# Final normalisation tail: gain product computed ahead of the row scale, into a separate output buffer

A Trainium2 kernel in raw Bass, reviewed for correctness before it was run.

## The reference

~~~python
import math
import jax, jax.numpy as jnp
from jax import lax
import numpy as np
D_MODEL = 1024
BATCH = 1
SEQ = 128
DEPTH = 2
DEC_BATCH = 1
DEC_SEQ = 512
PAST_LEN = 256
GRID_W = 64
Q_BLOCK = 128
ROPE_THETA = 10000.0
EPS = 1e-6
N_MOD = 6
HEAD_DIM = 64
MIX_W = D_MODEL
MLA_HEADS = 6
MLA_NOPE = 32
MLA_ROPE = 32
MLA_V = 64
KV_RANK = 128
GQA_HEADS = 6
GQA_KV_HEADS = 2
GQA_GROUP = GQA_HEADS // GQA_KV_HEADS
DIFF_HEADS = 4
DIFF_QK = 32
DIFF_V = 64
MLA_W = MLA_HEADS * MLA_V
GQA_W = GQA_HEADS * HEAD_DIM
DIFF_W = DIFF_HEADS * DIFF_V
IN_SIZES = (MLA_HEADS * (MLA_NOPE + MLA_ROPE), KV_RANK, MLA_ROPE,
            GQA_HEADS * HEAD_DIM, GQA_KV_HEADS * HEAD_DIM, GQA_KV_HEADS * HEAD_DIM,
            DIFF_HEADS * 2 * DIFF_QK, DIFF_HEADS * 2 * DIFF_QK, DIFF_HEADS * DIFF_V)
IN_COLS = sum(IN_SIZES)
N_GROUPS = 4
EXPERTS_PER_GROUP = 4
N_EXPERTS = N_GROUPS * EXPERTS_PER_GROUP
TOP_K = 2
D_FF_EXPERT = 256
kernel_name = 'hybrid_diffusion_prefix_trunk_step'
def rms_norm(x, g):
    xf = x.astype(jnp.float32)
    y = xf * lax.rsqrt(jnp.mean(xf * xf, axis=-1, keepdims=True) + EPS)
    return (y * g.astype(jnp.float32)).astype(x.dtype)
def axial_rope(n_tokens, rot_dim):
    rows = n_tokens // GRID_W
    row = jnp.repeat(jnp.arange(rows, dtype=jnp.float32), GRID_W)
    col = jnp.tile(jnp.arange(GRID_W, dtype=jnp.float32), rows)
    quarter = rot_dim // 4
    inv = ROPE_THETA ** (-jnp.arange(quarter, dtype=jnp.float32) / quarter)
    ang = jnp.concatenate([row[:, None] * inv, col[:, None] * inv], axis=-1)
    return jnp.cos(ang), jnp.sin(ang)
def apply_rope(x, cos, sin):
    half = x.shape[-1] // 2
    shape = (cos.shape[0],) + (1,) * (x.ndim - 3) + (half,)
    cos = cos.reshape(shape).astype(x.dtype)
    sin = sin.reshape(shape).astype(x.dtype)
    x1, x2 = x[..., :half], x[..., half:]
    return jnp.concatenate([x1 * cos - x2 * sin, x1 * sin + x2 * cos], axis=-1)
def attend(q, k, v):
    B, Sq, KH, G, dk = q.shape
    dv = v.shape[-1]
    nb = Sq // Q_BLOCK
    scale = dk ** -0.5
    qb = jnp.moveaxis(q.reshape(B, nb, Q_BLOCK, KH, G, dk), 1, 0)
    def one(qblk):
        s = jnp.einsum('bqhgd,bkhd->bhgqk', qblk, k).astype(jnp.float32) * scale
        p = jax.nn.softmax(s, axis=-1)
        return jnp.einsum('bhgqk,bkhe->bqhge', p.astype(v.dtype), v)
    o = lax.map(one, qb)
    return jnp.moveaxis(o, 0, 1).reshape(B, Sq, KH, G, dv)
def split_cols(z):
    out, start = [], 0
    for size in IN_SIZES:
        out.append(z[..., start:start + size])
        start += size
    return out
def token_tensors(h, w_in, kv_g, qn_g, kn_g, rope):
    B, S, _ = h.shape
    z = jnp.einsum('bsd,de->bse', h, w_in)
    pa, pckv, pkr, pqg, pkg, pvg, pqd, pkd, pvd = split_cols(z)
    q_a = pa.reshape(B, S, MLA_HEADS, MLA_NOPE + MLA_ROPE)
    ckv = rms_norm(pckv, kv_g)
    k_rope = pkr
    q_g = rms_norm(pqg.reshape(B, S, GQA_KV_HEADS, GQA_GROUP, HEAD_DIM), qn_g)
    k_g = rms_norm(pkg.reshape(B, S, GQA_KV_HEADS, HEAD_DIM), kn_g)
    v_g = pvg.reshape(B, S, GQA_KV_HEADS, HEAD_DIM)
    q_d = pqd.reshape(B, S, DIFF_HEADS, 2, DIFF_QK)
    k_d = pkd.reshape(B, S, DIFF_HEADS, 2, DIFF_QK)
    v_d = pvd.reshape(B, S, DIFF_HEADS, DIFF_V)
    if rope is not None:
        (c32, s32), (c64, s64) = rope
        q_a = jnp.concatenate([q_a[..., :MLA_NOPE], apply_rope(q_a[..., MLA_NOPE:], c32, s32)], axis=-1)
        k_rope = apply_rope(k_rope, c32, s32)
        q_g = apply_rope(q_g, c64, s64)
        k_g = apply_rope(k_g, c64, s64)
        q_d = apply_rope(q_d, c32, s32)
        k_d = apply_rope(k_d, c32, s32)
    return (q_a, q_g, q_d), (ckv, k_rope, k_g, v_g, k_d, v_d)
def mix(qs, kvs, w_uk, w_uv, lam_p, diff_g, lam_init, w_out):
    q_a, q_g, q_d = qs
    ckv, k_rope, k_g, v_g, k_d, v_d = kvs
    B, S = q_a.shape[:2]
    Sk = ckv.shape[1]
    k_nope = jnp.einsum('bkr,rhd->bkhd', ckv, w_uk)
    v_a = jnp.einsum('bkr,rhe->bkhe', ckv, w_uv)
    k_a = jnp.concatenate([k_nope, jnp.broadcast_to(k_rope[:, :, None, :], (B, Sk, MLA_HEADS, MLA_ROPE))], axis=-1)
    o_a = attend(q_a[:, :, :, None, :], k_a, v_a).reshape(B, S, MLA_W)
    o_g = attend(q_g, k_g, v_g).reshape(B, S, GQA_W)
    lp = lam_p.astype(jnp.float32)
    lam = jnp.exp(jnp.sum(lp[0] * lp[1])) - jnp.exp(jnp.sum(lp[2] * lp[3])) + lam_init
    o1 = attend(q_d[:, :, :, 0:1, :], k_d[:, :, :, 0], v_d)[:, :, :, 0]
    o2 = attend(q_d[:, :, :, 1:2, :], k_d[:, :, :, 1], v_d)[:, :, :, 0]
    o_d = rms_norm(o1.astype(jnp.float32) - lam * o2.astype(jnp.float32), diff_g) * (1.0 - lam_init)
    o_d = o_d.astype(o1.dtype).reshape(B, S, DIFF_W)
    o = jnp.concatenate([o_a, o_g, o_d], axis=-1)
    return jnp.einsum('bse,ed->bsd', o, w_out)
def hier_moe(h, w_grp, b_grp, w_rtr, b_rtr, w_gate, w_up, w_down):
    B, S, D = h.shape
    t = h.reshape(B * S, D)
    T = t.shape[0]
    g_prob = jax.nn.softmax((t @ w_grp + b_grp).astype(jnp.float32), axis=-1)
    g_top, g_idx = lax.top_k(g_prob, 1)
    e_logits = (t @ w_rtr + b_rtr).astype(jnp.float32).reshape(T, N_GROUPS, EXPERTS_PER_GROUP)
    e_sel = jnp.take_along_axis(e_logits, jnp.broadcast_to(g_idx[:, :, None], (T, 1, EXPERTS_PER_GROUP)), axis=1)[:, 0]
    e_top, e_idx = lax.top_k(jax.nn.softmax(e_sel, axis=-1), TOP_K)
    e_top = e_top / jnp.sum(e_top, axis=-1, keepdims=True)
    expert_id = g_idx * EXPERTS_PER_GROUP + e_idx
    weights = g_top * e_top
    gates = jnp.sum(jax.nn.one_hot(expert_id, N_EXPERTS, dtype=jnp.float32) * weights[..., None], axis=1)
    a = jnp.einsum('td,edf->tef', t, w_gate)
    u = jnp.einsum('td,edf->tef', t, w_up)
    hid = jax.nn.silu(a) * u * gates.astype(t.dtype)[..., None]
    y = jnp.einsum('tef,efd->td', hid, w_down)
    return y.reshape(B, S, D)
def block(x, cond, i, rope, ctx_kv, p):
    (norm1_g, norm2_g, w_mod, b_mod, w_in, kv_g, w_uk, w_uv, qn_g, kn_g, diff_lambda, diff_g, w_out,
     w_grp, b_grp, w_rtr, b_rtr, w_gate, w_up, w_down) = p
    mod = (jnp.einsum('bd,de->be', jax.nn.silu(cond), w_mod[i]) + b_mod[i]).reshape(cond.shape[0], N_MOD, D_MODEL)[:, :, None, :]
    shift1, scale1, gate1, shift2, scale2, gate2 = (mod[:, j] for j in range(N_MOD))
    h = rms_norm(x, norm1_g[i]) * (1 + scale1) + shift1
    qs, kv = token_tensors(h, w_in[i], kv_g[i], qn_g[i], kn_g[i], rope)
    if ctx_kv is None:
        kv_read = kv
    else:
        kv_read = tuple(jnp.concatenate([cached, own], axis=1) for cached, own in zip(ctx_kv, kv))
    lam_init = 0.8 - 0.6 * math.exp(-0.3 * i)
    x = x + gate1 * mix(qs, kv_read, w_uk[i], w_uv[i], diff_lambda[i], diff_g[i], lam_init, w_out[i])
    h = rms_norm(x, norm2_g[i]) * (1 + scale2) + shift2
    x = x + gate2 * hier_moe(h, w_grp[i], b_grp[i], w_rtr[i], b_rtr[i], w_gate[i], w_up[i], w_down[i])
    return x, kv
def setup_inputs(seed: int = 0) -> dict:
    key = jax.random.key(seed)
    ks = jax.random.split(key, 32)
    n = lambda k, shape, s=1.0: jax.random.normal(k, shape, jnp.float32) * s
    D = D_MODEL
    return {
        'x_prompt': n(ks[0], (BATCH, SEQ, D)),
        'x_sample': n(ks[1], (DEC_BATCH, DEC_SEQ, D)),
        'c': n(ks[2], (DEC_BATCH, D)),
        'cache_mla_ckv': n(ks[3], (DEC_BATCH, DEPTH, PAST_LEN, KV_RANK)),
        'cache_mla_krope': n(ks[4], (DEC_BATCH, DEPTH, PAST_LEN, MLA_ROPE)),
        'cache_gqa_k': n(ks[5], (DEC_BATCH, DEPTH, PAST_LEN, GQA_KV_HEADS, HEAD_DIM)),
        'cache_gqa_v': n(ks[6], (DEC_BATCH, DEPTH, PAST_LEN, GQA_KV_HEADS, HEAD_DIM)),
        'cache_diff_k': n(ks[7], (DEC_BATCH, DEPTH, PAST_LEN, DIFF_HEADS, 2, DIFF_QK)),
        'cache_diff_v': n(ks[8], (DEC_BATCH, DEPTH, PAST_LEN, DIFF_HEADS, DIFF_V)),
        'c_ctx': n(ks[9], (D,)),
        'norm1_g': 1.0 + n(ks[10], (DEPTH, D), 0.1),
        'norm2_g': 1.0 + n(ks[11], (DEPTH, D), 0.1),
        'w_mod': n(ks[12], (DEPTH, D, N_MOD * D), D ** -0.5),
        'b_mod': n(ks[13], (DEPTH, N_MOD * D), 0.02),
        'w_in': n(ks[14], (DEPTH, D, IN_COLS), D ** -0.5),
        'mla_kv_norm_g': 1.0 + n(ks[15], (DEPTH, KV_RANK), 0.1),
        'mla_w_uk': n(ks[16], (DEPTH, KV_RANK, MLA_HEADS, MLA_NOPE), KV_RANK ** -0.5),
        'mla_w_uv': n(ks[17], (DEPTH, KV_RANK, MLA_HEADS, MLA_V), KV_RANK ** -0.5),
        'gqa_q_norm_g': 1.0 + n(ks[18], (DEPTH, HEAD_DIM), 0.1),
        'gqa_k_norm_g': 1.0 + n(ks[19], (DEPTH, HEAD_DIM), 0.1),
        'diff_lambda': n(ks[20], (DEPTH, 4, DIFF_QK), 0.1),
        'diff_norm_g': 1.0 + n(ks[21], (DEPTH, DIFF_V), 0.1),
        'w_out': n(ks[22], (DEPTH, MIX_W, D), MIX_W ** -0.5),
        'moe_w_group': n(ks[23], (DEPTH, D, N_GROUPS), D ** -0.5),
        'moe_b_group': n(ks[24], (DEPTH, N_GROUPS), 0.01),
        'moe_w_router': n(ks[25], (DEPTH, D, N_EXPERTS), D ** -0.5),
        'moe_b_router': n(ks[26], (DEPTH, N_EXPERTS), 0.01),
        'moe_w_gate': n(ks[27], (DEPTH, N_EXPERTS, D, D_FF_EXPERT), D ** -0.5),
        'moe_w_up': n(ks[28], (DEPTH, N_EXPERTS, D, D_FF_EXPERT), D ** -0.5),
        'moe_w_down': n(ks[29], (DEPTH, N_EXPERTS, D_FF_EXPERT, D), D_FF_EXPERT ** -0.5),
        'final_norm_g': 1.0 + n(ks[30], (D,), 0.1),
    }
def reference(x_prompt, x_sample, c, cache_mla_ckv, cache_mla_krope, cache_gqa_k, cache_gqa_v,
              cache_diff_k, cache_diff_v, c_ctx, norm1_g, norm2_g, w_mod, b_mod, w_in,
              mla_kv_norm_g, mla_w_uk, mla_w_uv, gqa_q_norm_g, gqa_k_norm_g, diff_lambda, diff_norm_g,
              w_out, moe_w_group, moe_b_group, moe_w_router, moe_b_router, moe_w_gate, moe_w_up,
              moe_w_down, final_norm_g):
    p = (norm1_g, norm2_g, w_mod, b_mod, w_in, mla_kv_norm_g, mla_w_uk, mla_w_uv, gqa_q_norm_g,
         gqa_k_norm_g, diff_lambda, diff_norm_g, w_out, moe_w_group, moe_b_group, moe_w_router,
         moe_b_router, moe_w_gate, moe_w_up, moe_w_down)
    x = x_prompt
    ctx_states = []
    for i in range(DEPTH):
        x, kv = block(x, c_ctx[None, :], i, None, None, p)
        ctx_states.append(kv)
    y_prompt = rms_norm(x, final_norm_g)
    new_mla_ckv = jnp.stack([s[0] for s in ctx_states], axis=1)
    new_mla_krope = jnp.stack([s[1] for s in ctx_states], axis=1)
    new_gqa_k = jnp.stack([s[2] for s in ctx_states], axis=1)
    new_gqa_v = jnp.stack([s[3] for s in ctx_states], axis=1)
    new_diff_k = jnp.stack([s[4] for s in ctx_states], axis=1)
    new_diff_v = jnp.stack([s[5] for s in ctx_states], axis=1)
    n_lat = x_sample.shape[1]
    rope = (axial_rope(n_lat, MLA_ROPE), axial_rope(n_lat, HEAD_DIM))
    caches = (cache_mla_ckv, cache_mla_krope, cache_gqa_k, cache_gqa_v, cache_diff_k, cache_diff_v)
    x = x_sample
    for i in range(DEPTH):
        ctx_kv = tuple(cch[:, i] for cch in caches)
        x, _ = block(x, c, i, rope, ctx_kv, p)
    y_sample = rms_norm(x, final_norm_g)
    return (y_prompt, y_sample, new_mla_ckv, new_mla_krope, new_gqa_k, new_gqa_v, new_diff_k, new_diff_v)
_drawn_inputs = setup_inputs
def setup_inputs(seed=0):
    import zlib
    import numpy as np
    out = dict(_drawn_inputs(seed))
    spreads = {}
    factors = {'gqa_q_norm_g': 5.699, 'moe_b_group': 4.474, 'moe_b_router': 3.398}
    for name, (base, spread) in spreads.items():
        noise = np.random.default_rng([zlib.crc32(name.encode()), seed]).standard_normal(out[name].shape)
        drawn = base * np.exp(spread * noise) if base else spread * noise
        out[name] = __import__('jax').numpy.asarray(drawn.astype(out[name].dtype))
    for name, factor in factors.items():
        out[name] = (out[name] * factor).astype(out[name].dtype)
    return out
~~~

## The kernel before

This version passed the check below.

Parts that the change does not touch are left out, as marked.

~~~python
from contextlib import ExitStack, nullcontext
import numpy as np
import concourse.bass as bass
from concourse import mybir
F32 = mybir.dt.float32
I32 = mybir.dt.int32
BF16 = mybir.dt.bfloat16
ALU = mybir.AluOpType
ACT = mybir.ActivationFunctionType
AX = mybir.AxisListType
P = 128
D = 1024
KC = D // P
DEPTH = 2
T_CTX, T_LAT, PAST = 128, 512, 256
NT = (T_CTX + T_LAT) // P
EPS = 1e-6
GRID_W = 64
ROPE_THETA = 10000.0
RANK = 128
HM, HG, GKV, GJ, HD = 6, 6, 2, 3, 4
FF = 256
NE, NGRP, EPG = 16, 4, 4
BLK = [(0, 512), (512, 928), (928, 1440), (1440, 1952)]
N_PAIR = 2 * NT * P
HALF = P // 2
N_ET = ((N_PAIR + NE * HALF) // HALF - 1 + 1) // 2
N_HALF = 2 * N_ET
C_MAX = NT * P // HALF
MIN_ET = -(-N_PAIR // P)
EI_RING, EI_ARENA, EI_FORM, EI_LAST, EI_DONE = (N_ET * k for k in range(5))
EI_USED = EI_DONE + NE
N_SMALL_IN = 20
N_SMALL_FIRST = 12
N_SMALL_KEYS = 9
NU = 2 + NT
KCOL = [0, 128, 768, 256, 384, 512, 640]
SEEN = [0, 1, 3, 4, 5, 6]
KEYS = NU * P
N_PR = 10
N_U = 8
MAPS = 2 * N_PR
# ... lines 43 to 48 left out
UNIT_OF = {0: 0, 1: 1, 2: 2, 3: 3, 4: 4, 5: 5, 7: 6, 9: 7}
# ... lines 50 to 55 left out
WO_COLS = [(0, 384), (384, 768), (768, 1024)]
RING = 4
N_MOD = 12
MOD_FIRST = 4
MOD_CTX = 4
MOD_LAT = MOD_FIRST + MOD_CTX
MOD_STEPS = (10, 11, 13, 14)
def mod_of_step(k):
    if k in range(3, 3 + 2 * MOD_CTX, 2):
        return MOD_FIRST + (k - 3) // 2
    return MOD_LAT + MOD_STEPS.index(k) if k in MOD_STEPS else None
LATE = (3, 2, 0, 1)
X_LOADS = {1: (0, 1), 2: (2, 3, 4)}
def expert_at(q):
    return q % NGRP * EPG + q // NGRP
EVEN_SLOTS = (LATE[0], LATE[2])
# ... lines 72 to 94 left out
USES = ring_uses()
USE_AT = {u[:3]: g for g, u in enumerate(USES)}
SLOT_AT = {u[:3]: u[3] for u in USES}
USE_BEFORE = [max((h for h in range(g) if USES[h][3] == u[3]), default=None) for g, u in enumerate(USES)]
USE_CUM = [16 * sum({"moe": 0, "out": 4}.get(v[0], 1) for v in USES[:g + 1] if v[3] == u[3])
           for g, u in enumerate(USES)]
def trunk(nc, a, o):
    def scratch(name, shape, dt=F32):
        return nc.dram_tensor(name, shape, dt).ap()
# ... lines 104 to 107 left out
    with ctx:
        def sb(name, cols, dt=F32):
            return ctx.enter_context(nc.sbuf_tensor(name, [P, cols], dt))
        def sem(name):
            return ctx.enter_context(nc.semaphore(name))
        x = sb("x", NT * D)
        hT_region = sb("hT_region", KC * NT * P)
        ring = sb("ring", RING * 4096)
        arena = sb("arena", 6 * KEYS + NU * 768 + NT * D)
# ... lines 117 to 141 left out
        modrow = sb("modrow", 2 * 512)
        modcol = sb("modcol", 2 * 2 * KC)
        small = sb("small", 160)
        sums = sb("sums", 2 * MAPS)
        rec1 = sb("rec1", 4)
        msv = sb("msv", 4)
        negm = sb("negm", 6)
        coef = sb("coef", 2)
        desc = sb("desc", 4)
        lt = sb("lt", NT * NT)
        rout_w = sb("rout_w", 2 * NT)
        tok_id = sb("tok_id", NT)
        lane = sb("lane", P)
        lane_w = sb("lane_w", 64)
        slots_i = sb("slots_i", 2 * NT, I32)
        w_slot = sb("w_slot", N_ET)
        of_ctx = sb("of_ctx", N_ET)
        of_lat = sb("of_lat", N_ET)
        idx = sb("idx", N_ET, I32)
        experts_i = sb("experts_i", EI_USED + 1, I32)
        ps = ctx.enter_context(nc.psum_tensor("ps", [P, 8, 512], F32))
        x_t = [x[:, t * D:(t + 1) * D] for t in range(NT)]
        hT = hT_region[:].rearrange("p (c n) -> p c n", c=KC)
        slot = [ring[:, s * 4096:(s + 1) * 4096] for s in range(RING)]
        kT = arena[:, 0:6 * KEYS].rearrange("p (j n) -> p j n", j=6)
        V0 = 6 * KEYS
        V = arena[:, V0:V0 + NU * 768].rearrange("p (u n) -> p u n", u=NU)
        Q0 = V0 + NU * 768
        q_tok = [arena[:, Q0 + t * D:Q0 + (t + 1) * D] for t in range(NT)]
        gate1c, gate1l = arena[:, 1024:2048], arena[:, 0:1024]
        b2b = arena[:, 2048:4096].rearrange("p (k n) -> p k n", k=2)
        gate2c = qT[:, 0:D]
        gain_f = arena[:, 0:1024]
        gain_b = q_tok[4]
        last_scaled = q_tok[4]
        a2b = arena[:, Q0 + 2 * D:Q0 + 4 * D].rearrange("p (k n) -> p k n", k=2)
        DN0 = 4096
        y_out = [arena[:, 13312 + 1024 * s:13312 + 1024 * (s + 1)] for s in range(2)]
        hg = [hT_region[:, 1024 * s:1024 * (s + 1)] for s in range(2)]
        hgT = [hT_region[:, 2048 + 1024 * s:2048 + 1024 * (s + 1)].rearrange("p (c n) -> p c n", c=KC)
               for s in range(2)]
        gate_rows = [qT[:, D:2 * D], work[:, 2048:3072]]
        xn = [work[:, 1024 * s:1024 * (s + 1)] for s in range(2)]
        rope_c = work[:, 2048:2560]
        rope_s = work[:, 2560:3072]
        pr = [[ring[:, 3 * 4096 + 768 * (2 * s + k):3 * 4096 + 768 * (2 * s + k + 1)] for k in range(2)]
              for s in range(2)] + [[ring[:, 4 * 4096 - 1024:4 * 4096 - 256], q_tok[0][:, 0:768]]]
        prT = [work[:, 1536 * s:1536 * (s + 1)] for s in range(2)]
        dbuf = modrow[:, 0:768]
        dctx = ckvT[:]
        sq = modrow[:, 768:1024]
        oT = hT
        x2T = work[:, 0:1024].rearrange("p (c n) -> p c n", c=KC)
        h2 = work[:, 1024:2048]
        junk2 = qT[:, D:2 * D]
        col2rows = k_tok[0:4 * KC, 256:256 + P]
        w_rt2 = [v.rearrange("p (c n) -> p c n", c=KC) for v in (k_tok[:, 384:544], k_tok[:, 896:1056])]
        b_rt2 = k_tok[:, 544:584].rearrange("p (k n) -> p k n", k=2)
        prod2 = k_tok[:, 1056:1216].rearrange("p (n c) -> p n c", c=KC)
        part2 = k_tok[:, 1216:1256]
        a2col = small[:, 124:140].rearrange("p (k c) -> p k c", k=2)
        n2col = small[:, 71:79]
        ss2b = small[:, 79:80]
        col2 = k_tok[:, 584:616].rearrange("p (k j c) -> p k j c", k=2, j=2)
        cols2T = ps[:, 1, 384:416]
        sum2 = ps[:, 1, 416:456]
        xo_tmp = work[:, 2048:2432]
# ... lines 209 to 219 left out
        ss2, rs2 = small[:, 104:109], small[:, 109:114]
        ssf, rsf = small[:, 114:119], small[:, 119:124]
        fac, negh = small[:, 39:55], small[:, 55:71]
        by_step = lane_w[:, 0:64].rearrange("p (k n) -> p k n", k=2)
# ... lines 224 to 281 left out
        s_xout = sem("s_xout")
        s_xin = [sem(f"s_xin{t}") for t in range(NT)]
        x_final = sem("x_final")
        s_fill = sem("s_fill")
        s_final = sem("s_final")
        s_yleft = sem("s_yleft")
        c_const = sem("c_const")
        c_cond = sem("c_cond")
# ... lines 290 to 363 left out
        f_rs = sem("f_rs")
        f_out = sem("f_out")
        NP = NT * N_PR
        NS = 2 * NP
        NUT = NT * N_U
# ... lines 369 to 402 left out
        RT = [0]
# ... lines 404 to 425 left out
        assert RT[0] <= 2048
        r_wide = hT_region[:, 4352:4352 + N_HALF * NE]
        tile_hot = hT_region[:, 2048:2048 + 2 * NT * N_ET].rearrange("p (k i) -> p k i", i=N_ET)
        pair_ids = hT_region[:, 2560:2560 + 2 * NT * N_ET].bitcast(BF16).rearrange("p (k j i) -> p k j i", j=2, i=N_ET)
        weight_parts = arena[:, 2048:2048 + 3 * NT * N_ET].bitcast(BF16).rearrange("p (k j i) -> p k j i", j=3, i=N_ET)
        place_hot = hT_region[:, 3072:3072 + NT * P].bitcast(BF16).rearrange("p (k n) -> p k n", n=P)
        @block.sync
        def _(sp):
# ... lines 434 to 469 left out
            def load_x(l, tiles):
                for t in tiles:
                    sp.dma_start(x_t[t], x_rows[l][(1 + t) * P:(2 + t) * P, :]).then_inc(s_xin[t], 16)
            for g, (kind, l, i, at) in enumerate(USES):
                to = slot[at]
# ... lines 475 to 488 left out
                            if e < NE:
                                gate_up_of(l, e)
                            pass_on(gu_loaded, l, e - 2, wgu_landed, 32)
                            if RING <= e - 1 < NE:
                                down_of(l, e - 1)
                            pass_on(dn_loaded, l, e - 2, wd_landed, 16)
                    continue
                if kind == "in" and l >= 1 and i in X_LOADS:
                    if i == 1:
                        sp.wait_ge(x_final, l)
                    load_x(l - 1, X_LOADS[i])
                if USE_BEFORE[g] is not None:
                    slot_free(g)
                if kind == "out":
                    c0, c1 = WO_COLS[i]
                    wo, dst = a["w_out"][l], to[:, 0:KC * (c1 - c0)].rearrange("p (c n) -> p c n", c=KC)
                    for rows, p0, c_ in ((wo[0:384], 0, 0), (wo[384:576], 0, 3), (wo[576:768], 64, 3),
                                         (wo[768:1024], 0, 6)):
                        np_ = 64 if c_ == 3 else P
                        nc_ = 2 if c_ == 6 else 3
                        sp.dma_start(dst[p0:p0 + np_, c_:c_ + nc_, :],
                                     rows.rearrange("(c p) n -> p c n", p=np_)[:, :, c0:c1]
                                     ).then_inc(w_landed[at], 16)
                    continue
                name, (c0, c1) = {"mod": ("w_mod", (i * 512, (i + 1) * 512)), "in": ("w_in", BLK[min(i, 3)])}[kind]
                sp.dma_start(to[:, 0:KC * (c1 - c0)].rearrange("p (c n) -> p c n", c=KC),
                             a[name][l].rearrange("(p c) n -> p c n", c=KC)[:, :, c0:c1]
                             ).then_inc(w_landed[at], 16)
            sp.wait_ge(x_final, DEPTH)
            load_x(DEPTH - 1, range(NT))
            for t in range(NT):
                sp.wait_ge(f_out, t + 1)
                sp.dma_start(o["y_prompt"][0] if t == 0 else o["y_sample"][0, (t - 1) * P:t * P, :],
                             x_t[t]).then_inc(s_yleft, 16)
            sp.wait_ge(s_yleft, 16 * NT)
        @block.gpsimd
        def _(pool):
            dma = pool.dma_start
            for v in (ident[:], wuk[:], sel64[:], k_tok[:]):
                pool.memset(v, 0.0)
            pool.memset(tri[:], 1.0)
            pool.memset(ones_b[:], 1.0)
            pool.memset(ones[:], 1.0)
            pool.memset(lt[:], 1.0)
            pool.memset(negh, -0.5)
            pool.memset(inv9[:, 0:1], 1.0 / RANK)
            pool.memset(inv9[:, 1:9], 1.0 / 64)
            pool.iota(desc[:], pattern=[[-1, 4]], base=4, channel_multiplier=0,
                      allow_small_or_imprecise_dtypes=True)
            pool.iota(k64, pattern=[[HALF, C_MAX]], base=0, channel_multiplier=0,
                      allow_small_or_imprecise_dtypes=True)
            pool.iota(tok_id[:], pattern=[[P, NT]], base=0, channel_multiplier=1,
                      allow_small_or_imprecise_dtypes=True)
            pool.iota(lane[:], pattern=[[1, P]], base=0, channel_multiplier=0,
                      allow_small_or_imprecise_dtypes=True)
            pool.drain()
            pool.memset(k64[:, 0:1], -1.0)
            pool.affine_select(out=ident[:], in_=ident[:], compare_op=ALU.not_equal, fill=1.0, base=0,
                               pattern=[[-1, P]], channel_multiplier=1)
            pool.affine_select(out=tri[:], in_=tri[:], compare_op=ALU.is_gt, fill=0.0, base=0,
                               pattern=[[1, P]], channel_multiplier=-1)
            pool.affine_select(out=lt[:], in_=lt[:], compare_op=ALU.is_gt, fill=0.0, base=0,
                               pattern=[[1, NT], [-1, NT]], channel_multiplier=0)
            pool.drain()
            pool.memset(sel64[0:64, 0:1], 1.0 / 64)
            pool.drain()
            pool.memset(sel64[64:128, 1:2], 1.0 / 64)
            pool.drain()
            pool.sem_inc(c_const, 1)
            dma(x_t[0], a["x_prompt"][0]).then_inc(s_x0, 16)
            roots = [0]
            def rsqrt(out, v, n, more=None):
                if more is None:
                    pool.tensor_scalar(v, v, EPS, None, ALU.add).then_inc(eps_in, 1)
                else:
                    pool.tensor_scalar(v, v, more, EPS, ALU.add, ALU.add).then_inc(eps_in, 1)
# ... lines 565 to 628 left out
            for l in range(DEPTH):
# ... lines 630 to 682 left out
                def x_store(t):
                    pool.wait_ge(xo_done, l * 15 + 3 * t + 3)
                    dma(x_rows[l][(1 + t) * P:(2 + t) * P, :], x_t[t]).then_inc(s_xout, 16)
                for t in range(NT):
                    if t >= 1:
# ... lines 688 to 700 left out
                def y_store(i):
                    with if_used(pool, i):
# ... lines 703 to 707 left out
                        pool.indirect_dma_start(
                            out=x_rows[l], out_offset=bass.IndirectOffsetOnAxis(ap=idx[:, i:i + 1], axis=0),
                            in_=y_out[i % 2], in_offset=None, compute_op=ALU.add
                        ).then_inc(s_yout[l][i % 2], 16)
                for i in range(N_ET):
                    if i == 2:
                        load_tiles_used(pool, l)
                    with if_used(pool, i):
# ... lines 716 to 719 left out
                        pool.indirect_dma_start(
                            out=hg[i % 2], out_offset=None, in_=h_rows,
                            in_offset=bass.IndirectOffsetOnAxis(ap=idx[:, i:i + 1], axis=0)
                        ).then_inc(s_hg[l][i % 2], 16)
# ... lines 724 to 729 left out
                    if i == 3 and l + 1 == DEPTH:
                        dma(gain_f, row_b(a["final_norm_g"], D)).then_inc(s_final, 16)
                    if 3 <= i < 9 and l + 1 < DEPTH:
                        small_loads(l + 1, N_SMALL_IN * (i - 3) // 6, N_SMALL_IN * (i - 2) // 6)
# ... lines 734 to 743 left out
            for t in range(NT):
                pool.wait_ge(f_ss, t + 1)
                rsqrt(rsf[:, t:t + 1], ssf[:, t:t + 1], 1).then_inc(f_rs, 1)
            pool.wait_ge(s_final, 16)
            pool.wait_ge(s_ctxout, DEPTH * 96)
        @block.scalar
        def _(act):
# ... lines 751 to 759 left out
            def norm1_sums(l, t):
                if l >= 1:
                    act.wait_ge(s_xin[t], 16 * l)
                elif t == 0:
                    act.wait_ge(s_x0, 16)
                else:
                    act.wait_ge(s_setup_dma, 16)
                if t >= 2:
                    act.wait_ge(hT_done, l * 2 * NT + 2 * (t - 1))
                act.activation(xn[t % 2], x_t[t], ACT.Square, scale=D ** -0.5,
                               accum_out=ss1[:, t:t + 1]).then_inc(ss1_ready, 1)
            def key_copies_a(l, u):
# ... lines 772 to 789 left out
            def final_sums(t):
                act.wait_ge(s_xin[t], 16 * DEPTH)
                act.activation(work[:, 1024 * (t % 2):1024 * (t % 2 + 1)], x_t[t], ACT.Square, scale=D ** -0.5,
                               accum_out=ssf[:, t:t + 1]).then_inc(f_ss, 1)
                act.drain()
            for l in range(DEPTH):
# ... lines 796 to 862 left out
                for k in range(NP + 4):
# ... lines 864 to 877 left out
                    if p == 8 and t + 1 < NT:
                        query_copy(t + 1)
                    if k < N_PR and mod_of_step(k) is not None:
                        mod_copy(l, mod_of_step(k))
                def norm2_sums(t):
                    act.wait_ge(xo_done, l * 15 + 3 * t + 3)
                    act.activation(junk2, x_t[t], ACT.Square, scale=D ** -0.5,
                                   accum_out=ss2[:, t:t + 1]).then_inc(ss2_ready, 1)
                def last_sums(n, c0, c1, out):
                    act.wait_ge(xo_done, l * 15 + 3 * (NT - 1) + n + 1)
                    return act.activation(junk2[:, c0:c1], x_t[NT - 1][:, c0:c1], ACT.Square, scale=D ** -0.5,
                                          accum_out=out)
                def x2T_copy(t):
# ... lines 891 to 928 left out
                        if i >= 2:
                            act.wait_ge(y_evac_d[l], i - 1)
                        act.activation(gate_rows[i % 2], gate2l, ACT.Copy, scale=of_lat[:, i:i + 1]
                                       ).then_inc(lat_part[l], 1)
                load_tiles_used(act, l)
                rows_in(0)
                for i in range(N_ET + 1):
                    if i < N_ET:
                        gate_exp(i)
                    if i + 1 < N_ET:
                        rows_in(i + 1)
                    if i < N_ET:
                        latent_gate(i)
                if l + 1 < DEPTH:
                    key_copies_a(l + 1, 0)
                    key_copies_b(l + 1, 0)
                    key_copies_a(l + 1, 1)
                    key_copies_b(l + 1, 1)
                    norm1_sums(l + 1, 0)
                else:
                    for t in range(NT):
                        final_sums(t)
        @block.vector
        def _(dve):
            tt, ts, stt, cp = dve.tensor_tensor, dve.tensor_scalar, dve.scalar_tensor_tensor, dve.tensor_copy
            red = dve.tensor_reduce
            dve.wait_ge(c_e, 1)
            ts(cond_e[:], cond_e[:], 1.0, None, ALU.add)
            dve.drain()
            dve.reciprocal(cond_e[:], cond_e[:])
            dve.drain()
            tt(silu_c[:], cond[:], cond_e[:], ALU.mult).then_inc(c_cond, 1)
            dve.wait_ge(c_const, 1)
            def final_scale(t):
                dve.wait_ge(s_final, 16)
                dve.wait_ge(f_rs, t + 1)
                stt(x_t[t], x_t[t], rsf[:, t:t + 1], gain_f, ALU.mult, ALU.mult).then_inc(f_out, 1)
            for l in range(DEPTH):
                def mod_columns():
                    dve.wait_ge(modT_done, 2 * l + 2)
                    dve.wait_ge(s_first, (l + 1) * (16 * (N_SMALL_FIRST - N_SMALL_KEYS + 2)))
                    tt(mod_c, mod_colsT(l).rearrange("p (j c k) -> p j k c", j=2, k=2),
                       b1col[:].rearrange("p (j c) -> p j c", j=2).unsqueeze(2).to_broadcast([P, 2, 2, KC]), ALU.add)
                    dve.drain()
                    for k in range(2):
                        last = stt(mod_c[:, 1, k, :], mod_c[:, 1, k, :], 1.0, n1col[:], ALU.add, ALU.mult)
                    last.then_inc(a1_ready, 1)
                    dve.drain()
                def norm_x(t):
                    dve.wait_ge(rs1_ready, l * NT + t + 1)
                    ts(xn[t % 2], x_t[t], rs1[:, t:t + 1], None, ALU.mult).then_inc(xn_ready, 1)
                def hT_copy(t):
                    dve.wait_ge(hT_done, l * 2 * NT + 2 * t + 1)
                    for c in range(4):
                        k = min(t, 1)
                        last = ts(hT[:, c, t * P:(t + 1) * P], ps[:, 7, c * P:(c + 1) * P],
                                  mod_c[:, 1, k, c:c + 1], mod_c[:, 0, k, c:c + 1], ALU.mult, ALU.add)
                    last.then_inc(hT_evac, 1)
                def rotate(t, src, H, w, outs):
                    tab = rope[:, t * 96:(t + 1) * 96]
                    cos, sin = (tab[:, 0:16], tab[:, 16:32]) if w == 16 else (tab[:, 32:64], tab[:, 64:96])
                    n = H * 2 * w
                    C = rope_c[:, 0:n].rearrange("p (h k w) -> p h k w", h=H, k=2)
                    S = rope_s[:, 0:n].rearrange("p (h k w) -> p h k w", h=H, k=2)
                    s4 = src.rearrange("p h (k w) -> p h k w", k=2)
                    tt(C, s4, cos.unsqueeze(1).unsqueeze(1).to_broadcast([P, H, 2, w]), ALU.mult)
                    first = tt(S, s4, sin.unsqueeze(1).unsqueeze(1).to_broadcast([P, H, 2, w]), ALU.mult)
                    dve.drain()
                    for o_ in outs:
                        tt(o_[:, :, 0:w], C[:, :, 0, :], S[:, :, 1, :], ALU.subtract)
# ... lines 999 to 1001 left out
                def z_block(t, b):
# ... lines 1003 to 1053 left out
                    else:
                        rotate(t, z[:, 0:256].rearrange("p (h n) -> p h n", h=8), 8, 16,
                               [kt[:, 384:640].rearrange("p (h n) -> p h n", h=8)]).then_inc(z_used_d, 1)
                        dve.wait_ge(rs9_ready, l * NT + t + 1)
                        ts(kt[:, 0:128], kt[:, 0:128], rs9[:, 0:1], None, ALU.mult)
                        q3 = q_tok[t][:, 384:768].rearrange("p (h n) -> p h n", h=HG)
                        tt(q3, q3, rs9[:, 1:7].unsqueeze(2).to_broadcast([P, HG, 64]), ALU.mult)
# ... lines 1061 to 1090 left out
                tt(lam, lam4[:, 2:3], lam4[:, 3:4], ALU.subtract)
                ts(df_col[:], df_col[:], lconst[:, 1:2], None, ALU.mult)
                dve.drain()
                ts(neglam, lam, lconst[:, 0:1], -1.0, ALU.add, ALU.mult)
                dve.drain()
                def query_copy(t):
                    dve.wait_ge(qt_done, l * 2 * NT + 2 * t + 1)
                    cp(qT[:, (t % 2) * D:(t % 2) * D + 512], ps[:, 4, :]).then_inc(qt_evac_d, 1)
                def row_max(k, m):
# ... lines 1100 to 1104 left out
                    else:
                        i_ = ps[:, 2 * m:2 * m + 2, 0:384]
                        o_ = pr[k % 3][m].rearrange("p (a n) -> p a n", a=2)
                    ts(o_, i_, -pair_of(p)[4], None, ALU.mult, ALU.min, accum_out=col).then_inc(m_ready, 1)
                def mod_copy(j):
                    dve.wait_ge(mod_done, l * N_MOD + j + 1)
# ... lines 1111 to 1119 left out
                def difference(k):
# ... lines 1121 to 1125 left out
                    dve.drain()
                    stt(coef[:, 1:2], sums[:, c:c + 1], neglam, coef[:, 0:1], ALU.mult, ALU.mult)
                    dve.drain()
                    p1, p2 = pr[k % 3][0][:, 0:n], pr[k % 3][1][:, 0:n]
                    to = p1
                    if p in (6, 8):
# ... lines 1132 to 1136 left out
                        elif t == 1:
                            for j in range(2):
                                dve.wait_ge(s_rowout[j], 128 * (l + 1))
                    stt(to, p2, coef[:, 1:2], p1, ALU.mult, ALU.add).then_inc(d_ready, 1)
                def mean_squares(t):
                    s_ = sums[:, MAPS * (t % 2):MAPS * (t % 2 + 1)]
# ... lines 1143 to 1150 left out
                def normalise(t):
# ... lines 1152 to 1157 left out
                    o_ = oT[:, 6:8, t * P:(t + 1) * P]
                    stt(o_, o_, df_col[:], ps[:, 5, 256:512].rearrange("p (c n) -> p c n", c=2),
                        ALU.mult, ALU.mult).then_inc(oT_ready, 1)
                def mixer_columns():
                    dve.wait_ge(col2_done, l + 1)
                    cp(col2, cols2T.rearrange("p (k j c) -> p k j c", k=2, j=2)).then_inc(col2_used, 1)
                    dve.drain()
                    stt(a2col, col2[:, :, 1, :], 1.0, n2col.unsqueeze(1).to_broadcast([P, 2, KC]), ALU.add, ALU.mult)
                    dve.drain()
                    w = w_rt[:].rearrange("p (c n) -> p c n", c=KC)
# ... lines 1168 to 1181 left out
                def mixer_gain(q):
                    dve.wait_ge(s_a2, (l + 1) * (16 * 3))
                    stt(a2b[:, q, :], a2b[:, q, :], 1.0, gain_b, ALU.add, ALU.mult)
                query_copy(0)
                for k in range(NP + 1):
# ... lines 1187 to 1190 left out
                    if t == NT - 1:
# ... lines 1192 to 1197 left out
                        if p == 4:
                            mixer_bias()
                    if k >= N_PR and mod_of_step(k) is not None:
                        mod_copy(mod_of_step(k))
                    if k - 2 >= N_PR and (k - 2) % N_PR in UNIT_OF:
# ... lines 1203 to 1213 left out
                def x_add(t, b):
# ... lines 1215 to 1221 left out
                    dve.drain()
                    tt(x_t[t][:, c0:c1], x_t[t][:, c0:c1], xo_tmp[:, 0:c1 - c0], ALU.add).then_inc(xo_done, 1)
                    dve.drain()
                def mixer_in(t):
# ... lines 1226 to 1236 left out
                def mixer_in_last():
                    dve.wait_ge(s_hout, l * 80 + 16 * (NT - 1))
                    stt(h2, last_scaled, rs2[:, NT - 1:NT], b2b[:, 1, :], ALU.mult, ALU.add).then_inc(h2_ready, 1)
                def x2T_copy(t):
                    dve.wait_ge(x2T_done, l * 2 * (NT - 1) + 2 * t + 1)
# ... lines 1242 to 1250 left out
                def logits_in(t):
                    dve.wait_ge(rt_done, l * NT + t + 1)
                    dve.wait_ge(rs2_ready, l * NT + t + 1)
                    stt(logits[:, t, :], ps[:, 6, 0:20], rs2[:, t:t + 1], b_rt2[:, min(t, 1), :], ALU.mult, ALU.add
                        ).then_inc(lg_ready, 1)
                for t in range(NT):
# ... lines 1257 to 1275 left out
                G, E = logits[:, :, 0:4], logits[:, :, 4:20]
# ... lines 1277 to 1298 left out
                first_of(v3(r_es, 4), r_m1, r_o1)
                stt(r_es2, r_o1, -3.0e38, r_es, ALU.mult, ALU.add)
                dve.drain()
                red(r_m2, v3(r_es2, 4), AX.X, ALU.max)
# ... lines 1303 to 1328 left out
                tt(r_excl, r_incl, r_nt, ALU.subtract)
                ts(r_par, r_incl[:, 0:NE:2], 0.5, None, ALU.mult)
                dve.drain()
                halves = lane[:, 0:N_ET + 1]
                b7 = r_big[:, 0:NE // 2 * (N_ET + 1)].rearrange("p (e s) -> p e s", s=N_ET + 1)
                tt(b7, r_par.unsqueeze(2).to_broadcast([P, NE // 2, N_ET + 1]),
                   halves.unsqueeze(1).to_broadcast([P, NE // 2, N_ET + 1]), ALU.is_equal)
                ts(r_lim[:, 0:NE:2], r_nt[:, 0:NE:2], float(HALF), -float(HALF), ALU.mult, ALU.add)
                ts(r_lim[:, 1:NE:2], r_nt[:, 1:NE:2], 0.0, float(HALF), ALU.mult, ALU.add)
                dve.drain()
                red(r_par, b7, AX.X, ALU.add)
# ... lines 1340 to 1343 left out
                dve.drain()
                ts(r_par, r_par, -float(HALF), float(HALF), ALU.mult, ALU.add)
                dve.drain()
                par2 = r_par.unsqueeze(1).unsqueeze(3).to_broadcast([P, NT, NE // 2, 2])
                a4 = r_add.rearrange("p (t e k) -> p t e k", t=NT, k=2)
                tt(a4, a4, par2, ALU.mult)
                ts(r_excl, r_excl, float(HALF), None, ALU.mult)
                dve.drain()
                tt(r_excl[:, 1:NE:2], r_excl[:, 1:NE:2], r_par, ALU.subtract)
# ... lines 1353 to 1366 left out
                dve.drain()
                ts(r_lane, slots_i[:], P - 1, None, ALU.bitwise_and)
                ts(r_tile, slots_i[:], P.bit_length() - 1, None, ALU.arith_shift_right)
                dve.drain()
                tt(tile_hot, by_tile(r_tile), tiles, ALU.is_equal)
                dve.drain()
                ts(pair_ids[:, :, 0, :], tile_hot, tok_id[:, 1:2], None, ALU.mult)
                for k in range(2):
                    one = slice(k * NT, (k + 1) * NT)
# ... lines 1376 to 1392 left out
                cp(experts_i[row, EI_USED:EI_USED + 1], r_ends[row, NE - 1:NE])
                ts(experts_i[row, EI_LAST:EI_LAST + N_ET], r_last[row, :], 1.0, float(NE), ALU.add, ALU.min)
                dve.wait_ge(r_rows, l + 1)
                cp(r_row, ps[:, 6, 352 + N_ET:352 + 2 * N_ET])
                ts(w_slot[:], ps[:, 6, 352:352 + N_ET], tok_id[:, 0:1], None, ALU.max)
                dve.drain()
                stt(idx[:], r_row, float(P), w_slot[:], ALU.mult, ALU.add).then_inc(idx_ready, 1)
                ts(of_ctx[:], r_row, 0.0, None, ALU.is_equal)
                ts(of_lat[:], r_row, 0.0, None, ALU.is_gt)
                b8 = r_big[row, :].rearrange("p (i n) -> p i n", n=2 * NE)
                b9 = r_wide[row, :].rearrange("p (i n) -> p i n", n=2 * NE)
# ... lines 1404 to 1408 left out
                a_ = r_steps[row, 0:N_ET]
                ts(experts_i[row, EI_RING:EI_RING + N_ET], a_, 4096.0, 4096.0 * LATE[0], ALU.mult, ALU.add)
                ts(experts_i[row, EI_ARENA:EI_ARENA + N_ET], a_, 2048.0, DN0 + 2048.0 * LATE[0], ALU.mult, ALU.add)
                ts(experts_i[row, EI_FORM:EI_FORM + N_ET], r_steps[row, N_ET:2 * N_ET], 2.0, None, ALU.add
                   ).then_inc(experts_ready, 1)
                dve.wait_ge(r_exp, 2 * l + 2)
                red(r_gtop, v3(r_gex, 4), AX.X, ALU.add)
                ts(r_den, r_ex2, 1.0, None, ALU.add)
                dve.drain()
                tt(r_den, r_den, r_gtop, ALU.mult)
# ... lines 1419 to 1445 left out
                def hidden(i):
                    with if_used(dve, i):
                        G_ = ps[:, 2 + i % 2, :]
                        dve.wait_ge(sig_done[l], i + 1)
                        ts(sig[i % 2], sig[i % 2], 1.0, None, ALU.add)
                        dve.drain()
                        dve.reciprocal(sig[i % 2], sig[i % 2])
# ... lines 1453 to 1458 left out
                def hiddenT(i):
                    with if_used(dve, i):
                        dve.wait_ge(ht_done[l], i + 1)
                        if i >= 2:
                            dve.wait_ge(dn_done[l], i - 1)
                        cp(hidT[i % 2], ps[:, 4, 0:FF].rearrange("p (c n) -> p c n", c=2)).then_inc(ht_evac[l], 1)
                        dve.wait_ge(lat_part[l], i + 1)
                        g = gate_rows[i % 2]
                        stt(g, gate2c, of_ctx[:, i:i + 1], g, ALU.mult, ALU.add)
                def y_copy(i):
                    with if_used(dve, i):
                        dve.drain()
                        dve.wait_ge(dn_done[l], i + 1)
                        y_buffer_free(dve, l, i)
                        for k in range(2):
                            half = slice(512 * k, 512 * (k + 1))
                            last = stt(y_out[i % 2][:, half], ps[:, 5 + k, :], w_slot[:, i:i + 1],
                                       gate_rows[i % 2][:, half], ALU.mult, ALU.mult)
                        last.then_inc(y_evac_d[l], 1)
                    else_inc(dve, i, y_evac_d[l], 1, i)
                load_tiles_used(dve, l)
                rows_in(0)
                for i in range(N_ET + 1):
                    if i >= 1:
                        hiddenT(i - 1)
                    if i + 1 < N_ET:
                        rows_in(i + 1)
                    if i < N_ET:
                        hidden(i)
                    if i == 0:
                        slot_weights()
                    if i >= 1:
                        y_copy(i - 1)
            for t in range(NT):
                final_scale(t)
        @block.tensor
        def _(pe):
            mm = pe.matmul
            def tr(out, in_):
                return pe.transpose(out, in_, ident[:])
            pe.sem_inc(k2_done, 1)
            pe.sem_inc(hT_evac, 1)
            pe.sem_inc(kA_evac, 1)
            pe.sem_inc(kB_evac, 1)
            pe.wait_ge(c_cond, 1)
            pe.wait_ge(c_const, 1)
            def mod_chunk(l, j):
                g = USE_AT["mod", l, j]
                pe.wait_ge(w_landed[USES[g][3]], USE_CUM[g])
                if j == N_MOD - 1:
                    pe.wait_ge(mod_evac, l * N_MOD + j)
                elif j < MOD_LAT and l * N_MOD + j >= 2:
                    pe.wait_ge(mod_evac, l * N_MOD + j - 1)
                w = slot[USES[g][3]].rearrange("p (c n) -> p c n", c=KC)
                for c in range(KC):
                    for h in range(4):
                        last = mm(ps[32 * h:32 * h + 2, mod_bank(j), mod_cols(j)], silu_v[:, :, c],
                                  w[:, c, 128 * h:128 * (h + 1)], start=(c == 0), stop=(c == KC - 1))
                last.then_inc(mod_done, 1)
            def mod_T(l):
                pe.wait_ge(mod_evac, l * N_MOD + MOD_FIRST)
                if l >= 1:
                    pe.wait_ge(last_evac_d, 2 * l)
                for j in range(2):
                    if j == 1:
                        pe.wait_ge(modT_done, 2 * l + 1)
                    for c in range(KC):
                        at = 2 * (KC * j + c)
# ... lines 1527 to 1555 left out
            for l in range(DEPTH):
# ... lines 1557 to 1724 left out
                for k in range(NP + 3):
# ... lines 1726 to 1734 left out
                    if k >= 3 and (k - 3) % N_PR in UNIT_OF:
                        values(k - 3)
                    if k < N_PR and mod_of_step(k) is not None:
                        mod_chunk(l, mod_of_step(k))
                    if p == 0 and t >= 2:
# ... lines 1740 to 1946 left out
_INS = ['x_prompt', 'x_sample', 'c', 'cache_mla_ckv', 'cache_mla_krope', 'cache_gqa_k', 'cache_gqa_v',
# ... lines 1948 to 1951 left out
_OUTS = [('y_prompt', (1, T_CTX, D)), ('y_sample', (1, T_LAT, D)),
# ... lines 1953 to 1974 left out
def kernel(**inputs):
# ... lines 1976 to 1986 left out
    for name, v in given.items():
        arrays[f"in_{name}"] = v
        a[name] = nc.dram_tensor(f"in_{name}", v.shape, mybir.dt.from_np(v.dtype), kind="ExternalInput").ap()
    for name, shape in _OUTS:
        o[name] = nc.dram_tensor(f"out_{name}", shape, F32, kind="ExternalOutput").ap()
# ... lines 1992 to 1995 left out
~~~

## The change

The final RMS norm is split in two so that the multiplication by the gain no longer waits for the reciprocal root of each tile. The Vector engine computes `x * gain_f` into `x_gain[t]`, which reuses the idle `hT_region`, while ScalarE and GpSimd still produce `rsf`. It then scales each tile in place by its per-row factor. The gain of tile `t + 1` is issued ahead of the scale of tile `t` so the two steps are pipelined, and the output DMA now reads `x_gain`.

~~~diff
--- before.py
+++ after.py
@@ -171,8 +171,9 @@
         gate1c, gate1l = arena[:, 1024:2048], arena[:, 0:1024]
         b2b = arena[:, 2048:4096].rearrange("p (k n) -> p k n", k=2)
         gate2c = qT[:, 0:D]
         gain_f = arena[:, 0:1024]
+        x_gain = [hT_region[:, t * D:(t + 1) * D] for t in range(NT)]
         gain_b = q_tok[4]
         last_scaled = q_tok[4]
         a2b = arena[:, Q0 + 2 * D:Q0 + 4 * D].rearrange("p (k n) -> p k n", k=2)
         DN0 = 4096
@@ -518,9 +519,9 @@
             load_x(DEPTH - 1, range(NT))
             for t in range(NT):
                 sp.wait_ge(f_out, t + 1)
                 sp.dma_start(o["y_prompt"][0] if t == 0 else o["y_sample"][0, (t - 1) * P:t * P, :],
-                             x_t[t]).then_inc(s_yleft, 16)
+                             x_gain[t]).then_inc(s_yleft, 16)
             sp.wait_ge(s_yleft, 16 * NT)
         @block.gpsimd
         def _(pool):
             dma = pool.dma_start
@@ -958,12 +959,14 @@
             dve.reciprocal(cond_e[:], cond_e[:])
             dve.drain()
             tt(silu_c[:], cond[:], cond_e[:], ALU.mult).then_inc(c_cond, 1)
             dve.wait_ge(c_const, 1)
+            def final_gain(t):
+                dve.wait_ge(s_xin[t], 16 * DEPTH)
+                tt(x_gain[t], x_t[t], gain_f, ALU.mult)
             def final_scale(t):
-                dve.wait_ge(s_final, 16)
                 dve.wait_ge(f_rs, t + 1)
-                stt(x_t[t], x_t[t], rsf[:, t:t + 1], gain_f, ALU.mult, ALU.mult).then_inc(f_out, 1)
+                ts(x_gain[t], x_gain[t], rsf[:, t:t + 1], None, ALU.mult).then_inc(f_out, 1)
             for l in range(DEPTH):
                 def mod_columns():
                     dve.wait_ge(modT_done, 2 * l + 2)
                     dve.wait_ge(s_first, (l + 1) * (16 * (N_SMALL_FIRST - N_SMALL_KEYS + 2)))
@@ -1488,9 +1491,15 @@
                     if i == 0:
                         slot_weights()
                     if i >= 1:
                         y_copy(i - 1)
+            dve.wait_ge(s_final, 16)
+            final_gain(0)
             for t in range(NT):
+                if t + 1 < NT:
+                    final_gain(t + 1)
+                else:
+                    dve.drain()
                 final_scale(t)
         @block.tensor
         def _(pe):
             mm = pe.matmul
~~~

## The check

The check is the build for the chip, then a run in the instruction-level simulator with its race detector on. The run must end, and the outputs must be finite and agree with the reference within bounds. The ways it can end:

A. it passes
B. a data race: two accesses to the same memory (SBUF, PSUM or DRAM) that nothing orders, a PSUM bank conflict among them
C. a semaphore race: a wait that different increments can meet, or an increment or clear that is not ordered with a wait and can change what the wait sees
D. deadlock or hang: instructions wait on each other for ever, whether the build finds the cycle, the simulator stops, or the run times out
E. NaN or inf turns up in an output or on the way
F. wrong values: finite, but they differ from the reference by more than the check allows
G. a read of memory that was never written or still holds another tile's data, or an access out of bounds
H. the build refuses the kernel: no space, an operand or instruction that the hardware rules do not allow, or a check of the builder such as low-precision accumulation
I. the chip stops the program with an error

## The review, before the run

**Order inside the Vector engine (least trusted).** The old `final_scale` was one `stt` that read DMA-loaded `x_t`. It had no dependency on an earlier Vector instruction of the tail. The new code makes one. `tt(x_gain[t], x_t[t], gain_f, ALU.mult)` writes the tile and `ts(x_gain[t], x_gain[t], rsf[:, t:t + 1], ...)` reads it.

The issue order is G0, G1, S0, G2, S1, G3, S2, G4, S3, drain, S4.
- Between G0 and S0 stand only G1 and two waits.
- For tiles 1 to 3 two Vector instructions stand between write and read.
- Only tile 4 gets `dve.drain()`.

The waits do not order G0 before S0. `s_xin[1]` comes from SP's load. `f_rs` comes from GpSimd, fed by `f_ss` from ScalarE, fed by `s_xin`. `final_gain` increments no semaphore, so no chain starts at its completion.

The Trainium skill's VectorE page says the pipeline flush after an op does not make a same-engine read-after-write safe. It also says one intervening DVE op removed the stale read in the measurement. On silicon the values are therefore probably right. A detector that orders accesses by drains and semaphores gives no credit for distance.

The rest of the kernel follows the stricter rule:
- `tt(lam, ...)`, `ts(df_col[:], ...)`, then `dve.drain()` before `ts(neglam, lam, ...)`, although an op already stands between the write and the read of `lam`.
- `b7` is followed by two `ts` on `r_lim` and a drain before `red(r_par, b7, ...)`.
- `final_sums` alternates two 1024-column parts of `work` and still drains after each.

No shown line relies on an intervening op instead of a drain.

**Reuse of `hT_region`.** It has 8·5·128 = 5120 columns and `x_gain` takes 5·1024 = 5120, so it fits exactly. It covers `hg` (0:2048), `hgT` (2048:4096), `tile_hot`, `pair_ids`, `place_hot` and `r_wide` (4352 to 4928 with `N_HALF` = 36). `final_gain` waits on `s_xin[t]` at 32. SP raises that only after `sp.wait_ge(x_final, DEPTH)`, which by its use stands behind the last scatter-add. A scatter follows `y_evac_d`, which follows `dn_done`, which follows the transposes and matmuls that read `hg` and `hgT`. Skipped tiles touch nothing. `r_wide` is used in routing, many drains earlier. Safe as far as the shown lines go.

**`x_t`.** The SP load writes it; ScalarE's `final_sums` and `final_gain` only read it. `s_xin[t]` reaches 16 at layer 1 and 32 at the end, which matches `16 * DEPTH`.

**`gain_f`.** Its DMA is unchanged. `dve.wait_ge(s_final, 16)` now stands once, before the first reader.

**Output DMA.** SP waits `f_out >= t + 1`, raised by the `ts` that finishes `x_gain[t]`. There are five increments for five waits, and `s_yleft` ends at 80. The source was changed to match.

**Deadlock.** SP issues all five loads before its first `f_out` wait, so `final_gain(1)` ahead of `final_scale(0)` cannot block. The `s_final` DMA is issued outside the used-tile block. GpSimd and ScalarE do not wait on the new Vector work.

**Numerics and operands.** `(x*g)*r` against `(x*r)*g` is fp32 reordering. All operands are fp32 in SBUF starting at partition 0, [128, 1024] but for the [128, 1] scalar `rsf[:, t:t + 1]`. The in-place `ts` overlaps its input exactly. No PSUM is involved, and every `x_gain` element is written before the DMA.

The single open suspicion is G_t to S_t for tiles 0 to 3, first on `hT_region[:, 0:1024]`. No line closes it, because the drain sits in the `else` branch, which runs only at `t = 4`.

Chances: A 0.33, B 0.60, C 0.01, D 0.01, E 0.01, F 0.02, G 0.01, H 0.005, I 0.005.

Forecast: B.

## The result

The version failed with a data race.

~~~text
RaceCondition: Single-core race (core 0)
READ(hT_region) without proper synchronization with prior op WRITE(hT_region) which is DVE instruction #1537, but this READ is only synchronized with DVE instructions through #1536.
Prior Instruction I-7262 : DVE TensorTensor wait:S[s_xin0]>=32 out=[dt.float32@hT_region_set:[[5120, 128], [1, 1024]]] in=[dt.float32@x_set:[[5120, 128], [1, 1024]], dt.float32@arena_set:[[15872, 128], [1, 1024]]] op=AluOpType.mult 
Current Instruction I-7266 : DVE TensorScalarPtr wait:S[f_rs]>=1 out=[dt.float32@hT_region_set:[[5120, 128], [1, 1024]]] in=[dt.float32@hT_region_set:[[5120, 128], [1, 1024]], dt.float32@small_set+119:[[160, 128], [1, 1]]] op0=AluOpType.mult reverse0=False op1=AluOpType.bypass reverse1=False apply_transpose=False is_tensor_scalar_addr=False is_scalar_tensor_tensor=False is_tensor_tensor_scan=False negate_second_output=False  update:S[f_out]++1
~~~

## The repair

A later version passed the same check. Against the failing version:

~~~diff
--- before.py
+++ after.py
@@ -1491,20 +1491,19 @@
                     if i == 0:
                         slot_weights()
                     if i >= 1:
                         y_copy(i - 1)
             dve.wait_ge(s_final, 16)
             final_gain(0)
             for t in range(NT):
                 if t + 1 < NT:
                     final_gain(t + 1)
-                else:
-                    dve.drain()
+                dve.drain()
                 final_scale(t)
         @block.tensor
         def _(pe):
             mm = pe.matmul
             def tr(out, in_):
                 return pe.transpose(out, in_, ident[:])
             pe.sem_inc(k2_done, 1)
             pe.sem_inc(hT_evac, 1)
             pe.sem_inc(kA_evac, 1)
~~~

## Why

The failing lines are in the tail of the Vector block. `final_gain(t)` issues `tt(x_gain[t], x_t[t], gain_f, ALU.mult)`, and `final_scale(t)` then issues `ts(x_gain[t], x_gain[t], rsf[:, t:t + 1], None, ALU.mult)`. The second instruction reads what the first wrote, on the same engine. The version before had a single `stt` reading `x_t`, so this dependency is new.

The issue order of the failing loop is, with G for gain and S for scale: G0, G1, S0, G2, S1, G3, S2, G4, S3, drain, S4. `dve.drain()` sits in the `else` branch, which runs only when `t + 1 < NT` is false, at `t = 4`. So S0, S1, S2 and S3 each read a tile that no drain has covered since it was written.

The waits do not fill the gap. S0 waits for `f_rs`, which GpSimd raises after `f_ss`, which ScalarE raises after reading `x_t[t]`. That chain starts at the load. `final_gain` increments no semaphore, and no wait in this loop is on a semaphore that a later Vector instruction raises, so none stands for its completion.

The message names this pair. The prior instruction is a TensorTensor waiting `s_xin0 >= 32`, reading `x` at offset 0 and writing 1024 columns of `hT_region` at offset 0. That is G0, since `16 * DEPTH` is 32. The current one is a TensorScalarPtr waiting `f_rs >= 1` with its scalar at `small+119`. As `rsf` is `small[:, 119:124]`, that column is `rsf[:, 0:1]`, so this is S0 in trip `t = 0`. The write is DVE instruction #1537 and the read is ordered only through #1536, one short of it. Which wait or earlier drain supplies the order through #1536 is not shown.

The repair dedents the drain, so it runs in every trip before `final_scale(t)`:
- The drain at `t = 0` covers G0 and G1, so S0 is ordered after G0.
- The drains at `t = 1`, `2` and `3` cover G2, G3 and G4 respectively.
- S1 to S4 each read a tile whose drain came one trip earlier.

This supplies the missing order and does not merely hide the pair from the detector. On this count the drain at `t = 4`, the only one in the failing loop, is no longer needed for these reads. Dropping it is not run.

The other lines of the change have no part in the fault. The repaired version keeps `x_gain` over `hT_region`, the single `dve.wait_ge(s_final, 16)`, the changed multiplication order and the output DMA from `x_gain[t]`, and it passes.

The evidence does not show whether S1, S2 and S3 would also have been reported, because the message names only the pair that ends in S0. By the code they lack an ordering in the same way.

## On a chip

Probably little or no harm, though nothing guarantees it: the Trainium skill's VectorE page says a same-engine read-after-write with nothing between can return stale data on trn2, but that one intervening Vector op removed this in the measurement. Here G1 stands between G0 and S0, and two Vector instructions stand between each later write and read that lack a drain. This rests on that page and the issue order; no chip run is shown.

## The review in hindsight

The review forecast B and named the pair that the tool reported, G0 to S0 on `hT_region[:, 0:1024]`.

Two steps decided it. The first was writing out the issue order and seeing that the drain in the `else` branch runs only at `t = 4`. The second was asking what could order the two instead: "`final_gain` increments no semaphore, so no chain starts at its completion." That rules out the `f_rs` wait, which otherwise looks like an ordering because it comes before the read.

The review also kept two questions apart. It read the intervening instruction as probably enough on silicon, yet did not let that count for the detector. It supported this with the kernel's own habit of draining even where an op already stands between, as with `lam`.

Its closing of the `hT_region` reuse was borne out, since the repaired version keeps that placement and passes. No real flaw shows.

## What to carry to other kernels

When one Vector instruction is split into a write and a later read of the same buffer, find the drain or the semaphore that orders that pair in every trip. One instruction in between did not satisfy the race detector here. A wait on another engine's semaphore does not order the pair unless its chain starts at the completion of the write, or of something ordered after it such as a drain. In a software-pipelined loop, write out the issue order and check which trips a conditional drain really runs in.
